# A change to a kernel

A Trainium2 kernel in Tile. Each change is traced through the code before it is run; then its result is given, and at the end why.

## The inputs

From the reference program:

~~~python
D_MODEL = 2048
BATCH = 1
SEQ = 256
DEPTH = 1
DEC_BATCH = 8
DEC_SEQ = 16
PAST_LEN = 128
CHUNK = 64
D_POOL = D_MODEL
POOL_WINDOWS = (2, 4, 8, 16)
N_POOL_GROUPS = len(POOL_WINDOWS)
POOL_GROUP = D_POOL // N_POOL_GROUPS
POOL_KEEP = max(POOL_WINDOWS) - 1
D_INNER = 2 * D_MODEL
SSD_HEAD_DIM = 64
SSD_HEADS = D_INNER // SSD_HEAD_DIM
SSD_GROUPS = 8
HEADS_PER_GROUP = SSD_HEADS // SSD_GROUPS
D_STATE = 128
CONV_W = 4
D_CONV = D_INNER + 2 * SSD_GROUPS * D_STATE
SSD_CHUNK = CHUNK
NORM_GROUP = D_INNER // SSD_GROUPS
D_FF = 4 * D_MODEL
N_BRANCH = 2
OFF_POOL = 0
OFF_Z = OFF_POOL + D_POOL
OFF_XBC = OFF_Z + D_INNER
OFF_DT = OFF_XBC + D_CONV
OFF_GATE = OFF_DT + SSD_HEADS
IN_COLS = OFF_GATE + N_BRANCH * D_MODEL
EPS = 1e-6
kernel_name = 'hybrid_pool_ssd_stream_step'
_drawn_inputs = setup_inputs
def setup_inputs(seed: int = 0) -> dict:
    key = jax.random.key(seed)
    ks = jax.random.split(key, 24)
    f32 = jnp.float32
    nrm = lambda k, shape, s: jax.random.normal(k, shape, f32) * s
    dt0 = jnp.exp(jax.random.uniform(ks[9], (DEPTH, SSD_HEADS), f32, math.log(1e-3), math.log(1e-1)))
    return {
        'x_prompt': nrm(ks[0], (BATCH, SEQ, D_MODEL), 1.0),
        'x_sample': nrm(ks[1], (DEC_BATCH, DEC_SEQ, D_MODEL), 1.0),
        'state_pool': nrm(ks[2], (DEPTH, DEC_BATCH, POOL_KEEP, D_POOL), 1.0),
        'state_conv': nrm(ks[3], (DEPTH, DEC_BATCH, CONV_W - 1, D_CONV), 1.0),
        'state_ssm': nrm(ks[4], (DEPTH, DEC_BATCH, SSD_HEADS, SSD_HEAD_DIM, D_STATE), 0.1),
        'w_in': nrm(ks[5], (DEPTH, D_MODEL, IN_COLS), D_MODEL ** -0.5),
        'pool_w': nrm(ks[6], (DEPTH, N_POOL_GROUPS, POOL_GROUP, POOL_GROUP), POOL_GROUP ** -0.5),
        'pool_scale': 1.0 + nrm(ks[7], (DEPTH, D_POOL), 0.1),
        'conv_w': nrm(ks[8], (DEPTH, CONV_W, D_CONV), CONV_W ** -0.5),
        'conv_b': nrm(ks[10], (DEPTH, D_CONV), 0.01),
        'dt_bias': dt0 + jnp.log(-jnp.expm1(-dt0)),
        'a_log': jnp.log(jax.random.uniform(ks[11], (DEPTH, SSD_HEADS), f32, 1.0, 16.0)),
        'd_skip': 1.0 + nrm(ks[12], (DEPTH, SSD_HEADS), 0.1),
        'ssd_norm': 1.0 + nrm(ks[13], (DEPTH, D_INNER), 0.1),
        'w_pool_proj': nrm(ks[14], (DEPTH, D_POOL, D_MODEL), D_POOL ** -0.5),
        'w_ssd_proj': nrm(ks[15], (DEPTH, D_INNER, D_MODEL), D_INNER ** -0.5),
        'w_out': nrm(ks[16], (DEPTH, D_MODEL, D_MODEL), D_MODEL ** -0.5),
        'g_mix_pre': 1.0 + nrm(ks[17], (DEPTH, D_MODEL), 0.1),
        'g_mix_post': 1.0 + nrm(ks[18], (DEPTH, D_MODEL), 0.1),
        'w_up': nrm(ks[19], (DEPTH, D_MODEL, D_FF), D_MODEL ** -0.5),
        'w_down': nrm(ks[20], (DEPTH, D_FF, D_MODEL), D_FF ** -0.5),
        'g_mlp_pre': 1.0 + nrm(ks[21], (DEPTH, D_MODEL), 0.1),
        'g_mlp_post': 1.0 + nrm(ks[22], (DEPTH, D_MODEL), 0.1),
    }
def setup_inputs(seed=0):
    import zlib
    import numpy as np
    out = dict(_drawn_inputs(seed))
    spreads = {}
    factors = {'conv_b': 3.425}
    for name, (base, spread) in spreads.items():
        noise = np.random.default_rng([zlib.crc32(name.encode()), seed]).standard_normal(out[name].shape)
        drawn = base * np.exp(spread * noise) if base else spread * noise
        out[name] = __import__('jax').numpy.asarray(drawn.astype(out[name].dtype))
    for name, factor in factors.items():
        out[name] = (out[name] * factor).astype(out[name].dtype)
    return out
~~~

## The kernel

This version passes the check below. Parts that the changes do not touch are left out, as marked.

~~~python
from contextlib import ExitStack, nullcontext
import concourse.bass as bass
import concourse.tile as tile
from concourse import mybir
F32 = mybir.dt.float32
F32R = mybir.dt.float32r
I32 = mybir.dt.int32
AF = mybir.ActivationFunctionType
ALU = mybir.AluOpType
PSUM = bass.MemoryType.PSUM
DRAM = bass.MemoryType.DRAM
P = 128
T = 384
TP = 256
NB = 8
# ... lines 16 to 19 left out
NH = 64
# ... lines 21 to 26 left out
V_GPRE, V_GMLP, V_PSC, V_CW, V_CB, V_NRM, V_DSK, V_DTB, V_ALOG, V_END = 0, 16, 32, 48, 240, 288, 320, 352, 353, 384
def build(ctx, tc, io):
    nc = tc.nc
    v, s, te, gp, sy = nc.vector, nc.scalar, nc.tensor, nc.gpsimd, nc.sync
    consts = ctx.enter_context(tc.tile_pool(name="consts", bufs=1))
    wpool = ctx.enter_context(tc.tile_pool(name="wpool", bufs=3))
    psum = {}
    def banks(**kinds):
        psum.pop("stack", ExitStack()).close()
        psum["stack"] = ExitStack()
        for kind, n in kinds.items():
            name = f"ps_{kind}{psum.setdefault('turn', 0)}"
            psum[kind] = psum["stack"].enter_context(tc.tile_pool(name=name, bufs=n, space=PSUM, reuse_waits="tile"))
        psum["turn"] += 1
    ctx.callback(lambda: psum["stack"].close())
    banks(mm=4, ss=4)
    dram = ctx.enter_context(tc.tile_pool(name="dram", bufs=1, space=DRAM))
    cst = consts.tile([P, 352], F32, name="cst")
    rt = consts.tile([P, 128], F32, name="rt")
    vec = consts.tile([P, V_END], F32, name="vec")
# ... lines 47 to 52 left out
    def bank(kind, name):
        return psum[kind].tile([P, 512], F32, tag=kind, name=name)
    hold = [None, None]
    def behind(ins):
        return nullcontext() if ins is None else tc.issue_after(ins.ins)
    def wfetch(src, name):
        w = wpool.tile([P, 1024], F32, tag="w", name=f"w_{name}")
        sy.dma_start(w, src)
        return w, name
    def wsplit(f):
# ... lines 63 to 65 left out
        with behind(hold[0]):
            s.activation(h, w, AF.Copy)
        with behind(hold[1]):
            v.tensor_tensor(l, w, h.bitcast(F32), ALU.subtract)
        return h, l
    def wload(src, name):
        return wsplit(wfetch(src, name))
    def mm3(out, wh, wl, xh, xl, first, last):
        te.matmul(out, wh, xh, start=first, stop=False)
        te.matmul(out, wh, xl, start=False, stop=False)
        return te.matmul(out, wl, xh, start=False, stop=last)
    def half(o, q, wl_, rhs):
        h, l = wl_
        for k in range(8):
            i = q * 8 + k
            c = slice(k * P, k * P + P)
# ... lines 82 to 84 left out
    def proj(units, rhs, name):
        o = mmtile(f"pj_{name}")[:, :T]
        for q, src in enumerate(units):
            half(o, q, ready.pop(f"{name}_{q}", None) or wload(src, f"{name}_{q}"), rhs)
        return o
    def newton(pool, ms, shape, name):
# ... lines 91 to 93 left out
        for c in (3.0, 12.0, 768.0):
# ... lines 95 to 99 left out
            v.scalar_tensor_tensor(out=y, in0=a, scalar=c, in1=y, op0=ALU.subtract, op1=ALU.mult)
        v.tensor_scalar(y, y, -1.0 / 8192.0, None, ALU.mult)
        return y
    def rms_bc(pool, sumsq, n, name, after=None, keep=None):
        st = sstile(f"st_{name}")
        for b in range(3):
            te.matmul(st[:, b * 2 : b * 2 + 2], sumsq[:, b * P : b * P + P], ones[:, :2], start=True, stop=True)
        ms = pool.tile([P, 3], F32, tag="ms", name=f"ms_{name}")
        v.tensor_scalar(ms, st[:, 0:6:2], 1.0 / n, EPS, ALU.mult, ALU.add)
        y = newton(pool, ms, [P, 3], name)
        if keep is not None:
# ... lines 111 to 115 left out
        with behind(after):
# ... lines 117 to 119 left out
    chunk = lambda nm: [[dram.tile([P, 512], F32, name=f"{nm}_scr{i}_{b}") for b in range(3)] for i in range(4)]
    pp_scr, ma_scr, gb_scr = chunk("pp"), chunk("ma"), chunk("gb")
# ... lines 122 to 125 left out
    dec_scr = dram.tile([NH, NB], F32, name="dec_scr")
    turn = [0]
    DEPTH = 4
    spare, rawp = [None], [None]
    def split4(w, name):
# ... lines 131 to 135 left out
        s.activation(h, w, AF.Copy)
        v.tensor_tensor(l, w, h.bitcast(F32), ALU.subtract)
        return h, l
    def run(items, far=8):
        units = [x for x in items if isinstance(x, tuple)]
        n = len(units)
        got, hl = [None] * n, [None] * n
        def fetch(i):
            if i < n and units[i][0]:
                got[i] = units[i][0]()
        def prep(i):
            if i < n:
                hl[i] = units[i][1](got[i])
        def begin():
            for i in range(far):
                fetch(i)
            for i in range(DEPTH):
                prep(i)
        def rest():
            i = -1
            for x in items:
                if not isinstance(x, tuple):
                    x()
                    continue
                i += 1
                _, _, mm, post, soon = x
                if mm is None:
                    continue
                fetch(i + far)
                mm(hl[i])
                if soon:
                    post()
                prep(i + DEPTH)
                if not soon:
                    post()
                hl[i] = got[i] = None
        return begin, rest
    nothing = lambda *_: None
    def token_sums(t8, sf, sh, sl, k, wait=False):
        a11, a12 = t8[:, k, :P], t8[:, 4 + k.start : 4 + k.stop, :P]
        a21, a22 = t8[:, k, P:TP], t8[:, 4 + k.start : 4 + k.stop, P:TP]
        f = [sf[:, i, :, :] for i in range(4)]
        v.tensor_tensor(f[0], a22, a21, ALU.subtract)
        v.tensor_tensor(f[3], a11, a12, ALU.subtract)
# ... lines 180 to 192 stand in the diff
        srcs = dict(zip(NAMES, src))
        def add(d, n):
            v.tensor_tensor(raw[d], raw[d], raw[n], ALU.add)
        steps = [
            ("11", True, [(0, at(0, 0)), (7, at(0, 2))], nothing),
            ("12", True, [(8, at(0, 2))], lambda: add("11", "12")),
            ("21", True, [(1, at(4, 0)), (7, at(4, 2))], nothing),
            ("22", True, [(2, sm(3)), (8, at(4, 2))], lambda: add("12", "22")),
            ("11", False, [(4, sm(0))], lambda: add("22", "11")),
            ("12", False, [(6, sm(2))], lambda: add("21", "22")),
            ("22", False, [(5, sm(1))], nothing),
            ("21", False, [(3, at(4, 1))], nothing),
        ]
        begins, ends = {7: 0, 8: 1}, {7: 2, 8: 3}
        out = []
        for j, (kd, load, uses, then) in enumerate(steps):
# ... lines 209 to 215 stand in the diff
                def prep(_, j=j, q=q, kd=kd, hc=hc, then=then):
                    hl = split4(raw[kd][:, hc], f"{nm}_{j}_{q}")
                    if q:
                        then()
                    return hl
                def mm(hl, j=j, q=q, uses=uses, outs=outs):
                    if j == 0 and q == 0:
                        t2.extend(bank(tbank, f"t2_{nm}_{i}") for i in range(2))
                    if q == 0:
                        outs += [t2[r - 7] if r >= 7 else mmtile(f"wd{nm}_{r}") for r, _ in uses]
                    wh, wl = hl
                    for k2 in range(2):
                        k = q * 2 + k2
                        c = slice(k2 * 512, k2 * 512 + 512)
                        for (r, a), o in zip(uses, outs):
                            ah, al = a(k)
                            first = k == 0 and (r < 7 or begins[r] == j)
                            fin = k == 3 and (r < 7 or ends[r] == j)
                            te.matmul(o, ah, wh[:, c], start=first, stop=False)
                            te.matmul(o, ah, wl[:, c], start=False, stop=False)
                            te.matmul(o, al, wh[:, c], start=False, stop=fin)
                def post(j=j, q=q, uses=uses, outs=outs):
                    if q == 0:
                        return
                    for (r, _), o in zip(uses, outs):
                        if r < 7 or ends[r] == j:
                            evict(r, o)
                    extra(j)
                out.append((fetch if load else None, prep, mm, post, False))
        return out
    def outward(pool, tag="ev", bufs=3):
        def go(dst, o, first, name):
            e = pool.tile([P, 512], F32, tag=tag, name=f"ev_{name}", bufs=bufs)
            s.copy(e, o)
            if first:
                gp.dma_start(dst, e)
            else:
                gp.dma_start(dst, e, accum_op=ALU.add)
        return go
    def plain_unit(src, name, lhs, o, opened, first, fin, then):
        def mm(hl):
            if opened is not None:
                o.extend(opened())
            wh, wl = hl
            for k2 in range(2):
                c = slice(k2 * 512, k2 * 512 + 512)
                for b in range(3):
                    ah, al = lhs(k2, b)
                    te.matmul(o[b], ah, wh[:, c], start=first and k2 == 0, stop=False)
                    te.matmul(o[b], ah, wl[:, c], start=False, stop=False)
                    te.matmul(o[b], al, wh[:, c], start=False, stop=fin and k2 == 1)
        return (lambda: wfetch(src, name), lambda w: split4(*w), mm, then, False)
    def moving(o, units, lhs, tail, done):
        nk = len(lhs)
        def mm(b, wh, wl, k, k2):
            t = slice(b * P, b * P + P)
            c = slice(k2 * 512, k2 * 512 + 512)
# ... lines 273 to 276 left out
        n = len(units)
        for kp in range(n - tail):
            wh, wl = wload(*units[kp])
            for k2 in range(2):
                for b in range(3):
                    mm(b, wh, wl, kp * 2 + k2, k2)
        w = [wload(*units[kp]) for kp in range(n - tail, n)]
        for b in range(3):
            for i, (wh, wl) in enumerate(w):
                for k2 in range(2):
                    mm(b, wh, wl, (n - tail + i) * 2 + k2, k2)
            done(b)
    win = io["w_in"]
    def in_units(i):
        return [win[i, 0], win[i, 1]]
    main = ExitStack()
    small = main.enter_context(tc.tile_pool(name="small", bufs=1, side="right"))
    xgp = main.enter_context(tc.tile_pool(name="xgp", bufs=1, side="right"))
# ... lines 295 to 297 left out
    pha = ExitStack()
    pa = pha.enter_context(tc.tile_pool(name="pha", bufs=2, reuse_waits="tile"))
    def xload(lo, hi):
        for k in range(lo, hi):
            x = pa.tile([P, T], F32, name=f"x{k}", bufs=1)
            sy.dma_start(x, io["xT"][k])
            xr.append(x)
    def xsplit(lo, hi):
        for k in range(lo, hi):
# ... lines 307 to 309 left out
            g1 = vec[:, V_GPRE + k : V_GPRE + k + 1]
            s.activation(h, x, AF.Copy, scale=g1)
            v.scalar_tensor_tensor(out=l, in0=x, scalar=g1, in1=h.bitcast(F32), op0=ALU.mult, op1=ALU.subtract)
            xg.append((h, l))
    gp.dma_start(vec, io["vec"])
    warm = pa.tile([P, 512], mybir.dt.bfloat16, name="warm", bufs=1)
    gp.memset(warm, 0.0)
    wt = mmtile("warm_o")
    for _ in range(NWARM):
# ... lines 319 to 322 left out
    for c in (slice(0, 512), slice(512, 1024)):
        sy.dma_start(w[:, c], win[1, 0][:, c])
        xload(len(xr), len(xr) + 4)
        s.activation(h[:, c], w[:, c], AF.Copy)
        v.tensor_tensor(l[:, c], w[:, c], h[:, c].bitcast(F32), ALU.subtract)
    w0 = h, l
# ... lines 329 to 337 left out
    half(ps, 0, w0, xg)
# ... lines 339 to 346 left out
    sy.dma_start(cst[:, :C_MASK], io["cst"][:, :C_MASK])
    sy.dma_start(cst2, io["cst"][:, C_MASK:])
# ... lines 349 to 357 left out
    s.copy(rstd, rms_bc(pa, acc, DM, "x", keep=rt[:, :3]))
    pha.close()
    def dt_phase(pb):
        ps = proj(in_units(0), xg, "dt")
        n64 = lambda nm: pb.tile([NH, T], F32, name=nm)
        dtb = vec[:NH, V_DTB : V_DTB + 1]
        alog = vec[:NH, V_ALOG : V_ALOG + 1]
        nA = pb.tile([NH, 1], F32, name="nA")
        s.activation(nA, alog, AF.Exp)
        raw, ab, e, t1, t2, q = (n64(x) for x in ("raw", "ab", "e", "t1", "t2", "q"))
        v.tensor_tensor(raw, ps[:NH], rstd[:NH], ALU.mult)
        s.activation(ab, raw, AF.Abs, bias=dtb)
        s.activation(e, ab, AF.Exp, scale=-1.0)
# ... lines 371 to 378 left out
        v.tensor_scalar(raw, raw, dtb, 0.0, ALU.add, ALU.max)
        dt, cum = n64("dt"), n64("cum")
        v.scalar_tensor_tensor(out=dt, in0=q, scalar=2.0, in1=raw, op0=ALU.mult, op1=ALU.add)
        dta, we, dtw = n64("dta"), n64("we"), n64("dtw")
        v.tensor_scalar(dta, dt, nA, -1.0, ALU.mult, ALU.mult)
        v.tensor_tensor_scan(cum, cst2[:NH, C_SCAN - C_MASK : C_SCAN - C_MASK + T], dta, 0.0, ALU.mult, ALU.add)
        sy.dma_start(cum_scr, cum)
        nb = n64("nb")
        tot = pb.tile([NH, 1], F32, name="tot")
        v.tensor_tensor(tot, cum[:, 127:128], cum[:, 255:256], ALU.add)
        v.tensor_scalar(nb[:, :P], cum[:, :P], cum[:, 127:128], -1.0, ALU.subtract, ALU.mult)
        v.tensor_scalar(we[:, :P], cum[:, :P], tot, -1.0, ALU.subtract, ALU.mult)
        v.tensor_scalar(we[:, P:TP], cum[:, P:TP], cum[:, 255:256], -1.0, ALU.subtract, ALU.mult)
        cs = cum[:, TP:].rearrange("h (b t) -> h b t", b=NB)
        last = cs[:, :, TS_ - 1 : TS_]
        v.tensor_tensor(
            we[:, TP:].rearrange("h (b t) -> h b t", b=NB), last.to_broadcast([NH, NB, TS_]), cs, ALU.subtract
        )
        s.activation(we, we, AF.Exp)
        v.tensor_tensor(dtw, dt, we, ALU.mult)
        s.activation(nb[:, TP:], cum[:, TP:], AF.Exp)
        dec = pb.tile([NH, NB], F32, name="dec")
        s.activation(dec, last.squeeze(2), AF.Exp)
        sy.dma_start(dec_scr, dec)
        sy.dma_start(decb, dec_scr.partition_broadcast(P))
        srcs = [cum[:, i * P : i * P + P] for i in range(3)] + [dt[:, i * P : i * P + P] for i in range(3)]
        srcs += [dtw[:, i * P : i * P + P] for i in range(3)] + [nb[:, :P], nb[:, TP:]]
        for r in range(2):
            part = srcs[r * 8 : r * 8 + 8]
            o = sstile(f"tk{r}")
            for i, a in enumerate(part):
                te.transpose(o[:, i * NH : i * NH + NH], a, ident[:NH, :NH])
            v.tensor_copy(
                tok[:, r * 8 : r * 8 + len(part), :].rearrange("p a h -> p (a h)"), o[:, : len(part) * NH]
            )
# ... lines 414 to 420 stand in the diff
    temp = {}
    tstack = ExitStack()
    pc1 = tstack.enter_context(tc.tile_pool(name="phc", bufs=1, reuse_waits="tile"))
    pc2 = tstack.enter_context(tc.tile_pool(name="phc2", bufs=2, reuse_waits="tile"))
    pbufs = []
    for i in range(2):
# ... lines 427 to 465 stand in the diff
        bf = pbufs[k % 2]
        pv = bf[:, 15:271]
        sv = bf[:, 271:].rearrange("p (b t) -> p b t", b=NB)
        made = []
        def scaled():
            v.tensor_tensor(pv, ps[:, :TP], rstd[:, :TP], ALU.mult)
            v.tensor_tensor(
                sv[:, :, 15:],
                ps[:, TP:].rearrange("p (b t) -> p b t", b=NB),
                rstd[:, TP:].rearrange("p (b t) -> p b t", b=NB),
                ALU.mult,
            )
        def windows():
            stg = pc2.tile([P, 9, 15], F32, tag="stg", name=f"pstg{k}")
            s.copy(stg[:, 0, :], bf[:, 256:271])
            s.copy(stg[:, 1:, :], sv[:, :, 16:])
            gp.dma_start(io["new_pool"][k], stg)
            cur, sh = bf, 1
            while sh < w:
                nx = pc2.tile([P, 519], F32, tag="win", name=f"win{k}_{sh}")
                lo = 2 * sh - 1
                v.tensor_tensor(nx[:, lo:], cur[:, lo:], cur[:, lo - sh : 519 - sh], ALU.add)
                cur, sh = nx, sh * 2
            d = pc2.tile([P, T], F32, tag="d", name=f"d{k}")
            made.append(d)
            v.scalar_tensor_tensor(
                out=d[:, :TP], in0=cur[:, 15:271], scalar=1.0 / w, in1=pv, op0=ALU.mult, op1=ALU.subtract
            )
            v.scalar_tensor_tensor(
                out=d[:, TP:].rearrange("p (b t) -> p b t", b=NB),
                in0=cur[:, 271:].rearrange("p (b t) -> p b t", b=NB)[:, :, 15:],
                scalar=1.0 / w,
                in1=sv[:, :, 15:],
                op0=ALU.mult,
                op1=ALU.subtract,
            )
            rc = cst2[:, C_RC - C_MASK + gi * 16 : C_RC - C_MASK + gi * 16 + 16]
            v.tensor_tensor(d[:, :16], cur[:, 15:31], rc, ALU.mult)
            v.tensor_tensor(d[:, :16], d[:, :16], pv[:, :16], ALU.subtract)
        def high():
            h = m1.tile([P, T], F32R, tag=f"dh{k4}", name=f"dh{k}", bufs=1)
            l = m1.tile([P, T], F32R, tag=f"dl{k4}", name=f"dl{k}", bufs=1)
            s.activation(h, made[0], AF.Copy)
            dd[gi][k4] = (h, l)
        def low():
            h, l = dd[gi][k4]
            v.tensor_tensor(l, made[0], h.bitcast(F32), ALU.subtract)
        return scaled, windows, high, low
    def map_mm(gi, hf, h, l):
        outs = []
        for n2 in range(2):
            o = bank("pl" if "pl" in psum else "mm", f"pw{gi * 4 + hf * 2 + n2}")[:, :T]
            for k in range(4):
                c = slice((n2 * 4 + k) * P, (n2 * 4 + k + 1) * P)
                mm3(o, h[:, c], l[:, c], dd[gi][k][0], dd[gi][k][1], k == 0, k == 3)
            outs.append(o)
        return outs
    def map_post(gi, hf, outs):
        for n2, o in enumerate(outs):
            n = gi * 4 + hf * 2 + n2
            ah = m1.tile([P, T], F32R, tag=f"ah{n % 8}", name=f"ah{n}")
            al = m1.tile([P, T], F32R, tag=f"al{n % 8}", name=f"al{n}")
            sc = vec[:, V_PSC + n : V_PSC + n + 1]
            s.activation(ah, o, AF.Copy, scale=sc)
            v.scalar_tensor_tensor(out=al, in0=o, scalar=sc, in1=ah.bitcast(F32), op0=ALU.mult, op1=ALU.subtract)
            A[n] = (ah, al)
    def pool_units(k):
        ps, stages = [], []
        out = []
        for q in range(2):
            def mm(hl, q=q):
                if q == 0:
                    ps.append(mmtile(f"pj_p{k}")[:, :T])
                    stages.extend(pool_post(k, ps[0]))
                half(ps[0], q, hl, xg)
            out.append((lambda q=q: wfetch(win[1 + k, q], f"p{k}_{q}"), lambda w: split4(*w), mm, nothing, False))
        return out + [lambda i=i: stages[i]() for i in range(4)]
    def map_units(gi):
        out = []
        for hf in range(2):
            outs = []
            def mm(hl, hf=hf, outs=outs):
                outs += map_mm(gi, hf, *hl)
            def post(hf=hf, outs=outs):
# ... lines 550 to 623 stand in the diff
        def keep(w, name=name):
            ready[name] = wsplit(w)
        units.append((lambda src=src, name=name: wfetch(src, name), keep, None, None, False))
    begin, rest = run(units)
    begin()
# ... lines 629 to 635 stand in the diff
    late = main.enter_context(tc.tile_pool(name="late", bufs=1, side="right"))
    tok = late.tile([P, 11, NH], F32, name="tok")
    decb = late.tile([P, NH, NB], F32, name="decb")
    with tc.tile_pool(name="phdt", bufs=1, reuse_waits="tile") as pdt:
        dt_phase(pdt)
    with tc.tile_pool(name="phd", bufs=2, reuse_waits="tile") as pd, tc.tile_pool(
        name="phd1", bufs=1, reuse_waits="tile"
    ) as pd1:
        bst = []
        for i in range(2):
            b = pd1.tile([P, 4, 2, P], F32R, name=f"bst{i}")
            gp.memset(b.bitcast(F32), 0.0)
            bst.append(b)
        cst_ = pd1.tile([P, 48, 9, 3], F32, name="cstate")
        gp.dma_start(cst_, io["state_conv"])
        cbuf = []
        for i in range(3):
            b = pd1.tile([P, 24, 19], F32, name=f"cbuf{i}")
            gp.memset(b[:, 0, :3], 0.0)
            cbuf.append(b)
        seg = lambda a: a.rearrange("p (b t) -> p b t", b=24)
        ncv = [0]
        def conv(ui, c, tag, nb):
            ps = proj(in_units(ui), xg, f"x{c}")
            b = cbuf[ncv[0] % 3]
            ncv[0] += 1
            v.tensor_tensor(b[:, :, 3:], seg(ps), seg(rstd), ALU.mult)
            s.copy(b[:, 16:, :3], cst_[:, c, 1:])
            s.copy(b[:, 1:16, :3], b[:, 0:15, 16:])
            s.copy(cst_[:, c], b[:, 15:, 16:])
            a = pd.tile([P, T], F32, tag="cacc", name=f"cacc{c}")
            w = lambda j: vec[:, V_CW + c * 4 + j : V_CW + c * 4 + j + 1]
# ... lines 668 to 673 left out
            s.activation(o, a, AF.Silu, bias=vec[:, V_CB + c : V_CB + c + 1])
            return o
        for g in range(G):
# ... lines 677 to 680 left out
            for j in range(4):
                xs.append(conv(u0 + 2 + j, g * 4 + j, "xs", 6))
# ... lines 683 to 685 left out
            for j in range(4):
# ... lines 687 to 690 left out
                zs.append(z)
# ... lines 692 to 695 left out
            s.copy(Bk.rearrange("p b n -> p (b n)"), tr[:, :TP])
            Bhl = pd.tile([P, 2, P], F32R, tag="Bhl", name=f"Bhl{g}", bufs=1)
            s.activation(Bhl[:, 0, :], tr[:, TP:T], AF.Copy)
            v.tensor_tensor(Bhl[:, 1, :], tr[:, TP:T], Bhl[:, 0, :].bitcast(F32), ALU.subtract)
            bscr = b_scr[g]
            sy.dma_start(bscr, Bhl.bitcast(F32))
            bs = bst[g % 2]
            for p4 in range(4):
                for h2 in range(2):
                    sy.dma_start(
# ... lines 706 to 709 left out
            v.tensor_tensor(
                Cm,
                CT[:, TP:].unsqueeze(1).to_broadcast([P, 2, P]),
# ... lines 713 to 716 left out
            for sb, t0, c0, n in ((0, 0, 0, 256), (1, P, 256, P), (2, TP, T, P)):
# ... lines 718 to 723 left out
            for j in range(4):
                nm = f"{g}_{j}"
                h0 = g * 8 + j * 2
                j2 = j % 2
                if j2 == 0:
                    hs = pd.tile([P, NB, 2 * P], F32, tag="hs", name=f"hs{nm}")
                    sy.dma_start(hs, io["ssm"][g * 2 + j // 2])
                    xhl = pd.tile([P, 2, 2, P], F32R, tag="xhl", name=f"xhl{nm}", bufs=1)
                cbc = pd.tile([P, 2, T], F32, tag="cbc", name=f"cbc{nm}")
                sy.dma_start(cbc, cum_scr[h0 : h0 + 2, :].partition_broadcast(P))
                tr = sstile(f"trx{nm}")
# ... lines 735 to 737 left out
                xdt = pd.tile([P, 3, P], F32, tag="xdt", name=f"xdt{nm}")
                xdw = pd.tile([P, 3, P], F32, tag="xdw", name=f"xdw{nm}")
                for o, i in ((xdt, 3), (xdw, 6)):
                    v.tensor_tensor(
                        o.rearrange("p b (h q) -> p b h q", h=2),
                        tv,
                        tok[:, i : i + 3, h0 : h0 + 2].unsqueeze(3).to_broadcast([P, 3, 2, 64]),
                        ALU.mult,
                    )
                s.activation(xhl[:, 0, j2, :], xdw[:, 2, :], AF.Copy)
                v.tensor_tensor(xhl[:, 1, j2, :], xdw[:, 2, :], xhl[:, 0, j2, :].bitcast(F32), ALU.subtract)
                E = pd.tile([P, 2, 512], F32, tag="E", name=f"E{nm}")
                for hh in range(2):
                    s.activation(
                        E[:, hh, P:TP], cbc[:, hh, P:TP], AF.Exp, bias=tok[:, 9, h0 + hh : h0 + hh + 1]
                    )
                    for b, e0 in enumerate((0, TP, T)):
                        v.tensor_scalar(
                            E[:, hh, e0 : e0 + P],
                            cbc[:, hh, b * P : b * P + P],
                            tok[:, b, h0 + hh : h0 + hh + 1],
                            0.0,
                            ALU.subtract,
# ... lines 761 to 763 left out
                s.activation(E[:, :, TP:], E[:, :, TP:], AF.Exp)
                v.tensor_tensor(E, E, cbm.unsqueeze(1).to_broadcast([P, 2, 512]), ALU.mult)
                yi = sstile(f"yi{nm}")
# ... lines 767 to 775 left out
                yis = pd.tile([P, P], F32, tag="yis", name=f"yis{nm}")
                v.tensor_tensor(
                    yis.rearrange("p (h q) -> p h q", h=2),
                    yi[:, :P].rearrange("p (h q) -> p h q", h=2),
                    tok[:, 10, h0 : h0 + 2].unsqueeze(2).to_broadcast([P, 2, 64]),
                    ALU.mult,
                )
                Y = sstile(f"Y{nm}")
                for sb, e0, c0, n in ((0, 0, 0, TP), (1, TP, P, P), (2, T, TP, P)):
# ... lines 785 to 793 left out
                te.matmul(Y[:, TP:T], yis, ident, start=False, stop=True, skip_group_check=True)
                x = xs[j]
                v.scalar_tensor_tensor(
                    out=x,
                    in0=x,
                    scalar=vec[:, V_DSK + g * 4 + j : V_DSK + g * 4 + j + 1],
# ... lines 800 to 806 left out
                else:
                    q = pd.tile([P, T], F32, tag="ysq", name=f"ysq{nm}", bufs=1)
                    s.activation(q, zs[j], AF.Square)
                    gp.tensor_tensor(ssum, ssum, q, ALU.add)
                pp = sstile(f"pp{nm}")
                for b in range(2):
                    te.matmul(pp[:, :P], xdw[:, b, :], Bk[:, b, :], start=b == 0, stop=b == 1)
                pe = pd.tile([P, P], F32, tag="pe", name=f"pe{nm}")
                s.copy(pe, pp[:, :P])
                gp.dma_start(io["new_ssm_p"][g * 4 + j], pe)
                if j2 == 1:
                    qd = g * 2 + j // 2
                    xscr = x_scr[qd]
                    sy.dma_start(xscr, xhl.bitcast(F32))
                    xst = pd.tile([P, 4, 2 * P], F32R, tag="xst", name=f"xst{nm}", bufs=1)
                    for p4 in range(4):
                        sy.dma_start(
# ... lines 824 to 826 left out
                    v.tensor_tensor(
                        hs.rearrange("p b (h q) -> p b h q", h=4),
                        hs.rearrange("p b (h q) -> p b h q", h=4),
                        decb[:, h0 - 2 : h0 + 2, :]
                        .rearrange("p h b -> p b h")
                        .unsqueeze(3)
                        .to_broadcast([P, NB, 4, 64]),
                        ALU.mult,
                    )
                    for r in range(4):
                        su = sstile(f"su{nm}_{r}")
# ... lines 838 to 841 left out
                    gp.dma_start(io["new_ssm_s"][qd], hs)
            def finish(after, g=g, zs=zs, ssum=ssum):
                bc = rms_bc(pd, ssum, 512, f"g{g}", after)
                for j in range(4):
                    i = g * 4 + j
                    v.scalar_tensor_tensor(
                        out=zs[j], in0=zs[j], scalar=vec[:, V_NRM + i : V_NRM + i + 1], in1=bc, op0=ALU.mult, op1=ALU.mult
                    )
                    gp.dma_start(a_scr[i], zs[j])
            if g == G - 1:
                finish(None)
        gp.dma_start(io["new_conv"], cst_)
    for nb in range(2):
        o = [mmtile(f"gb{nb}_{b}") for b in range(3)]
        def gated(b):
            t = late.tile([P, 512], F32, tag="gbt", name=f"gbt{nb}_{b}", bufs=2)
            s.activation(t, o[b], AF.Sigmoid, scale=rt[:, b : b + 1])
# ... lines 859 to 862 left out
    mp = mpool.enter_context(tc.tile_pool(name="mp", bufs=1, side="right", reuse_waits="tile"))
    ms_ = []
    with tc.tile_pool(name="phe", bufs=1, reuse_waits="tile") as pe1, tc.tile_pool(name="phe2", bufs=2, reuse_waits="tile") as pe2:
# ... lines 866 to 874 left out
        def merge_pair(p, sink):
            def load(r):
                a = pe2.tile([P, 512], F32, tag="sv", name=f"sv{p}_{r}", bufs=4)
                gp.dma_start(a, seven[p][r])
                return a
# ... lines 880 to 913 left out
        for nb in range(4):
# ... lines 915 to 939 left out
    res = ctx.enter_context(tc.tile_pool(name="res", bufs=1, reuse_waits="tile"))
# ... lines 941 to 944 left out
    x1_pool = x1_hold.enter_context(tc.tile_pool(name="x1p", bufs=1, reuse_waits="tile"))
# ... lines 946 to 962 left out
    with tc.tile_pool(name="phf", bufs=1, side="right", reuse_waits="tile") as pf, tc.tile_pool(
        name="phf2", bufs=2, side="right", reuse_waits="tile"
    ) as pf2:
        hm = pf.tile([P, 3, DM], F32, name="hm")
        st = pf.tile([P, 3, 4], F32, name="st1")
        ys = []
        for nb in range(4):
# ... lines 970 to 996 left out
    pga = pga_hold.enter_context(tc.tile_pool(name="pga", bufs=1, side="right", reuse_waits="tile"))
    xs2 = []
    for k in range(KD):
# ... lines 1000 to 1004 left out
        g1 = vec[:, V_GMLP + k : V_GMLP + k + 1]
# ... lines 1006 to 1008 left out
    with tc.tile_pool(name="phn", bufs=1, side="right", reuse_waits="tile") as pn, tc.tile_pool(
        name="phn2", bufs=2, side="right", reuse_waits="tile"
    ) as pn2:
        st = pn.tile([P, 3, 4], F32, name="st2")
# ... lines 1013 to 1025 left out
    pg = ctx.enter_context(tc.tile_pool(name="phg", bufs=1, reuse_waits="tile"))
    t8 = pg.tile([P, 8, T], F32, name="t8")
    sf = pg.tile([P, 4, 2, P], F32, name="sf")
    sh = pg.tile([P, 4, 4, P], F32R, name="sh")
    sl = pg.tile([P, 4, 4, P], F32R, name="sl")
    raws = ExitStack()
    rawp[0] = raws.enter_context(tc.tile_pool(name="phr", bufs=4, reuse_waits="tile"))
# ... lines 1033 to 1050 left out
    def up_units(c8, hh, skip=0):
        out = []
        for f8 in range(skip, 8):
            f = c8 * 8 + f8
            ps = []
            for q in range(2):
# ... lines 1057 to 1060 left out
                def post(f=f, f8=f8, q=q, ps=ps):
                    if q:
                        hh.append(up_evict(f, ps[0]))
# ... lines 1064 to 1067 left out
    def down_units(c8, p, hh):
        nm = f"{c8}_{p}"
# ... lines 1070 to 1083 left out
    def begin_last():
        raws.close()
        fin = ctx.enter_context(tc.tile_pool(name="fin", bufs=1, reuse_waits="tile"))
        for p in range(2):
            ac.append([fin.tile([P, 512], F32, name=f"ac{p}_{i}") for i in range(9)])
# ... lines 1089 to 1099 left out
    def enter_last():
# ... lines 1101 to 1103 left out
        lp = ctx.enter_context(tc.tile_pool(name="lastp", bufs=1, side="right", reuse_waits="tile"))
        tail["lp2"] = ctx.enter_context(tc.tile_pool(name="lastp2", bufs=2, side="right", reuse_waits="tile"))
# ... lines 1106 to 1132 left out
    def last_units(hh):
        out = []
        for nb in range(4):
# ... lines 1136 to 1145 left out
            for kp in range(4):
# ... lines 1147 to 1159 left out
                def post(nb=nb, kp=kp, o=o):
                    if nb < 2 and kp == 1:
                        merge(nb)
                    if nb < 3 and kp == 3:
                        last_done(nb, range(3), o)
# ... lines 1165 to 1182 left out
    units = up_units(0, hs_[0], 1)
# ... lines 1184 to 1189 left out
    fetch, prep, mm, post, soon = last[0]
# ... lines 1191 to 1198 left out
    begin, rest = run(units)
# ... lines 1200 to 1208 left out
    same = (i[:, None] // TS_) == (i[None, :] // TS_)
# ... lines 1210 to 1235 left out
def kernel(**inputs):
# ... lines 1237 to 1248 left out
    vec = np.zeros((P, V_END), np.float32)
# ... lines 1250 to 1293 left out
    io = {k: nc.dram_tensor(k, x.shape, F32, kind="ExternalInput").ap() for k, x in d.items()}
    for k, shp in outs.items():
        io[k] = nc.dram_tensor(k, shp, F32, kind="ExternalOutput").ap()
# ... lines 1297 to 1314 left out
~~~

## The check

Each version is built for the chip and then run in the instruction-level simulator with its race detector on. The run must end, and the outputs must be finite and agree with the reference within bounds. A version can fail by a data race, a semaphore race, a deadlock, NaN or inf, wrong values, a read of memory that it has not written, or a refusal by the build. The simulator fills memory that was never written with NaN and refuses most reads of bytes that still belong to an earlier tile. Tile gives a tile its slot at its first write; tiles of one tag take their slots in the order in which the code first writes them, while other ready work may be reordered; a deadlock over slots is found when the kernel is built. The race detector takes semaphore waits and drains, with what follows from them, as order. Queue order serves between TensorE's matmuls and transposes, except in the row-tile case below; on another engine it does not order a compute instruction's write after an earlier compute instruction's read, whatever the distance. It also counts as data races, when nothing orders them, two engines on one PSUM bank and 32-partition quadrant, reads included; two matmuls from different row tiles of one tiling mode into one bank and quadrant; and two Pool instructions in which different Q7 cores both read or both write the same 16 partitions, the cores being counted from each operand's start partition. A wait on an engine's compute instruction covers its earlier compute instructions. Most reads of SBUF or PSUM bytes last written under another tensor's name are refused, padding included.

## Change 1, to the kernel above

~~~diff
--- before.py
+++ after.py
@@ -180,13 +180,12 @@
         v.tensor_tensor(f[3], f[3], f[0], ALU.add)
         v.tensor_tensor(f[2], a11, a21, ALU.subtract)
         v.scalar_tensor_tensor(out=f[1], in0=f[0], scalar=-1.0, in1=a11, op0=ALU.mult, op1=ALU.subtract)
+        if wait:
+            return
         s.activation(sh[:, :, k, :], sf, AF.Copy)
-        low = lambda: v.tensor_tensor(sl[:, :, k, :], sf, sh[:, :, k, :].bitcast(F32), ALU.subtract)
-        if wait:
-            return low
-        low()
+        v.tensor_tensor(sl[:, :, k, :], sf, sh[:, :, k, :].bitcast(F32), ALU.subtract)
     NAMES = ("11", "12", "22", "21")
-    def fast_units(nm, src, tok, sums, tbank, evict, extra=nothing):
+    def fast_units(nm, src, tok, sums, tbank, evict, extra=nothing, ahead=None):
         raw, t2 = {}, []
         at = lambda k0, b: lambda k: tok(k0 + k, b)
         sm = lambda i: lambda k: [sums[0][:, i, k, :], sums[1][:, i, k, :]]
@@ -209,7 +208,9 @@
             outs = []
             for q in range(2):
                 hc = slice(q * 1024, q * 1024 + 1024)
-                def fetch(kd=kd, q=q, hc=hc):
+                def fetch(j=j, kd=kd, q=q, hc=hc):
+                    if j == 0 and q == 0 and ahead is not None:
+                        ahead()
                     if q == 0:
                         raw[kd] = rawp[0].tile([P, 2048], F32, tag="raw", name=f"raw{nm}_{kd}")
                     sy.dma_start(raw[kd][:, hc], srcs[kd][:, hc])
@@ -414,7 +415,7 @@
     m1_hold = ExitStack()
     m1 = m1_hold.enter_context(tc.tile_pool(name="m1", bufs=1, reuse_waits="tile"))
     spare[0] = m1
-    m1_away = outward(m1, bufs=2)
+    m1_away = outward(m1, bufs=3)
     dd = [[None] * 4 for _ in range(4)]
     A = [None] * KD
     xsum = [m1.tile([P, 4, 4, P], F32R, name=f"xs{i}") for i in "hl"]
@@ -427,39 +428,57 @@
         b = pc1.tile([P, 519], F32, name=f"pbuf{i}")
         gp.memset(b[:, :15], 0.0)
         pbufs.append(b)
-    def begin_half(kb):
-        temp["pst"] = pc1.tile([P, 8, NB, 15], F32, tag="pst", name=f"pst{kb}")
-        gp.dma_start(temp["pst"], io["state_pool"][:, kb * 8 : kb * 8 + 8])
-        st = ExitStack()
-        px = st.enter_context(tc.tile_pool(name=f"px{kb}", bufs=1, reuse_waits="tile"))
-        x8 = px.tile([P, 8, T], F32, name=f"x8_{kb}")
-        sf = px.tile([P, 4, 2, P], F32, name=f"xsf{kb}")
-        gp.dma_start(x8, io["xT"][kb * 8 : kb * 8 + 8].rearrange("k p t -> p k t"))
-        def scale(ks):
-            for k in ks:
-                g1 = vec[:, V_GPRE + kb * 8 + k : V_GPRE + kb * 8 + k + 1]
-                s.activation(x8[:, k, :], x8[:, k, :], AF.Copy, scale=g1)
-        def open_raw():
-            st.close()
-            temp["raws"] = ExitStack()
-            rawp[0] = temp["raws"].enter_context(tc.tile_pool(name=f"m1r{kb}", bufs=4, reuse_waits="tile"))
-        lows = []
-        sums = lambda lo: lows.append(token_sums(x8, sf, *xsum, slice(lo, lo + 2), wait=True))
-        return [
-            lambda: scale((0, 4)),
-            lambda: scale((1, 5)),
-            lambda: sums(0),
-            lambda: (lows[0](), scale((2, 6))),
-            lambda: scale((3, 7)),
-            lambda: sums(2),
-            lambda: (lows[1](), open_raw()),
+    rawp[0] = tstack.enter_context(tc.tile_pool(name="m1r", bufs=4, reuse_waits="tile"))
+    def x_sums(kb):
+        parts = []
+        def load():
+            for i in range(2):
+                t = rawp[0].tile([P, 2048], F32, tag="raw", name=f"x4_{kb}_{i}")
+                x4 = t[:, : 4 * T].rearrange("p (k t) -> p k t", k=4)
+                sf = t[:, 4 * T :].rearrange("p (i k t) -> p i k t", i=4, k=1)
+                for hf in range(2):
+                    k0 = kb * 8 + hf * 4 + i * 2
+                    sy.dma_start(x4[:, hf * 2 : hf * 2 + 2, :], io["xT"][k0 : k0 + 2].rearrange("k p t -> p k t"))
+                parts.append((x4, sf))
+        def scale(i):
+            for hf in range(2):
+                for k in range(2):
+                    c = V_GPRE + kb * 8 + hf * 4 + i * 2 + k
+                    x = parts[i][0][:, hf * 2 + k, :]
+                    s.activation(x, x, AF.Copy, scale=vec[:, c : c + 1])
+        def sums(i, k):
+            x4 = parts[i][0]
+            a11, a12 = x4[:, k, :P], x4[:, 2 + k, :P]
+            a21, a22 = x4[:, k, P:TP], x4[:, 2 + k, P:TP]
+            f = [parts[k][1][:, j, 0, :] for j in range(4)]
+            v.tensor_tensor(f[0], a22, a21, ALU.subtract)
+            v.tensor_tensor(f[3], a11, a12, ALU.subtract)
+            v.tensor_tensor(f[3], f[3], f[0], ALU.add)
+            v.tensor_tensor(f[2], a11, a21, ALU.subtract)
+            v.scalar_tensor_tensor(out=f[1], in0=f[0], scalar=-1.0, in1=a11, op0=ALU.mult, op1=ALU.subtract)
+        def high(i, k):
+            s.activation(xsum[0][:, :, i * 2 + k, :], parts[k][1][:, :, 0, :], AF.Copy)
+        def low(i, k):
+            o = slice(i * 2 + k, i * 2 + k + 1)
+            v.tensor_tensor(xsum[1][:, :, o, :], parts[k][1], xsum[0][:, :, o, :].bitcast(F32), ALU.subtract)
+        both = lambda f, i: lambda: (f(i, 0), f(i, 1))
+        return load, [
+            lambda: scale(0),
+            lambda: (scale(1), both(sums, 0)()),
+            both(high, 0),
+            both(low, 0),
+            both(sums, 1),
+            both(high, 1),
+            both(low, 1),
         ]
-    def end_half():
-        temp["raws"].close()
-        rawp[0] = None
     def history(k):
+        if k > 15:
+            return
+        if k % 2 == 0:
+            temp["pst"] = pc2.tile([P, 2, NB, 15], F32, tag="pst", name=f"pst{k}")
+            gp.dma_start(temp["pst"], io["state_pool"][:, k : k + 2])
         sv = pbufs[k % 2][:, 271:].rearrange("p (b t) -> p b t", b=NB)
-        s.copy(sv[:, :, :15], temp["pst"][:, k % 8])
+        s.copy(sv[:, :, :15], temp["pst"][:, k % 2])
     def pool_post(k, ps):
         gi, k4 = k // 4, k % 4
         w = WINDOWS[gi]
@@ -550,74 +569,104 @@
                 map_post(gi, hf, outs)
             out.append((lambda hf=hf: wfetch(io["pool_w"][gi, hf], f"pw{gi}_{hf}"), lambda w: split4(*w), mm, post, True))
         return out
-    def gate_units(kb):
-        fast = []
+    def fast_gates(kb, ahead=None):
+        out = []
         for p in range(3):
-            fast += fast_units(
+            out += fast_units(
                 f"f{kb}_{p}",
                 [io["w_fast"][kb, p, i] for i in range(4)],
                 lambda k, b: [y[:, b * P : b * P + P] for y in xg[kb * 8 + k]],
                 xsum,
                 "t2",
                 lambda r, o, p=p: m1_away(seven[p][r], o, kb == 0, f"f{kb}_{p}_{r}"),
+                ahead=ahead if p == 0 else None,
             )
-        slow = []
+        return out
+    def pool_products(kb):
+        out = []
+        def drain(nb, o, b):
+            m1_away(pp_scr[nb][b], o[b], kb == 0, f"pp{kb}_{nb}_{b}")
         for nb in range(4):
             o = []
             for kp in range(4):
-                def post(nb=nb, kp=kp, o=o):
-                    if kp == 3:
-                        for b in range(3):
-                            m1_away(pp_scr[nb][b], o[b], kb == 0, f"pp{kb}_{nb}_{b}")
-                slow.append(
-                    plain_unit(
-                        io["w_pp"][nb, kb * 4 + kp],
-                        f"pp{kb}_{nb}_{kp}",
-                        lambda k2, b, kp=kp: [y[:, b * P : b * P + P] for y in A[kb * 8 + kp * 2 + k2]],
-                        o,
-                        (lambda nb=nb: [bank("pl", f"pp{kb}_{nb}_{b}") for b in range(3)]) if kp == 0 else None,
-                        kp == 0,
-                        kp == 3,
-                        post,
-                    )
+                u = plain_unit(
+                    io["w_pp"][nb, kb * 4 + kp],
+                    f"pp{kb}_{nb}_{kp}",
+                    lambda k2, b, kp=kp: [y[:, b * P : b * P + P] for y in A[kb * 8 + kp * 2 + k2]],
+                    o,
+                    (lambda nb=nb: [bank("pl", f"pp{kb}_{nb}_{b}") for b in range(3)]) if kp == 0 else None,
+                    kp == 0,
+                    kp == 3,
+                    nothing,
                 )
-        return fast, slow
-    def spread(fast, slow):
-        n, m = len(fast), len(slow)
-        out = []
-        for i, u in enumerate(slow):
-            out += fast[n * i // m : n * (i + 1) // m] + [u]
+                out.append((2.3, u, [lambda nb=nb, o=o, b=b: drain(nb, o, b) for b in range(3)] if kp == 3 else [], kp == 0))
         return out
-    def pool_items(ks, extra, maps):
-        out = []
-        w0 = h0 = l0 = nothing
+    def pool_groups(ks):
+        out, late_ = [], []
         for k in ks:
             q0, q1, s1, s2, s3, s4 = pool_units(k)
-            out += [q0, w0] + extra[:1]
-            out += maps.get(k, [])
-            out += [q1, h0, s1, lambda k=k: k < 15 and history(k + 1), l0] + extra[1:2]
-            extra = extra[2:]
-            w0, h0, l0 = s2, s3, s4
-        return out + extra, [w0, h0, l0]
-    def half_items(kb, ks, extra, maps):
-        out, rest = pool_items(ks, extra, maps)
-        fast, slow = gate_units(kb)
-        out += fast[:1] + rest[:1] + fast[1:2] + rest[1:2] + fast[2:3] + rest[2:] + fast[3:8]
-        return out + map_units(2 * kb + 1) + spread(fast[8:], slow)
-    FIRST = 4
-    for f in begin_half(0):
-        f()
+            out.append((1, q0, [lambda f=late_[:1]: [g() for g in f]], False))
+            out.append((1, q1, [lambda f=late_[1:2], g=s1, k=k: ([h() for h in f], g(), history(k + 1)), *late_[2:]], False))
+            late_ = [s2, s3, s4]
+        return out, late_
+    def weave(fast, fill):
+        out, queue, credit = [], [], 0
+        fast = list(fast)
+        def put(u):
+            out.append(u)
+            if queue:
+                out.append(queue.pop(0))
+        for weight, u, tasks, tight in fill:
+            credit += weight
+            if u is None:
+                queue += tasks
+            while credit >= 1 and fast:
+                put(fast.pop(0))
+                credit -= 1
+            if u is not None:
+                if tight:
+                    out.extend(queue)
+                    queue.clear()
+                put(u)
+                queue += tasks
+        for u in fast:
+            put(u)
+        return out + queue
+    def with_maps(gi):
+        return [(1, u, [], False) for u in map_units(gi)]
+    def mixed(a, b):
+        out = []
+        for x, y in zip(a, b):
+            out += [x, y]
+        return out + a[len(b) :] + b[len(a) :]
+    FIRST = 6
+    load0, sums0 = x_sums(0)
+    load0()
     history(0)
     for k in range(FIRST):
         ps = early[k] if k < 3 else proj(in_units(1 + k), xg, f"p{k}")
         for f in pool_post(k, ps):
             f()
         history(k + 1)
-    units = half_items(0, range(FIRST, 8), [], {FIRST + 1: map_units(0)})
-    units += [end_half]
-    second = []
-    lazy = lambda i: lambda: (second.extend(begin_half(1) + [lambda: history(8)]) if i == 0 else None, second[-1]() if i == 0 else None, second[i]())
-    units += half_items(1, range(8, 16), [lazy(i) for i in range(7)], {13: map_units(2)})
+        if k == 4:
+            for hf in range(2):
+                map_post(0, hf, map_mm(0, hf, *wload(io["pool_w"][0, hf], f"pw0_{hf}")))
+    for f in sums0:
+        f()
+    head, after = pool_groups(range(FIRST, 8))
+    units = [x for _, u, tasks, _ in head for x in [u, *tasks]]
+    load1, sums1 = x_sums(1)
+    fast0, fast1 = fast_gates(0), fast_gates(1, load1)
+    tiles, after1 = pool_groups(range(8, 12))
+    tiles2, after2 = pool_groups(range(12, 16))
+    pp0, pp1 = pool_products(0), pool_products(1)
+    split = mixed(tiles, pp0[:8])
+    split[-1][2].extend(after1)
+    tiles2[-1][2].extend(after2)
+    tiles2[0][2][:0] = sums1
+    fill = [(6, None, after, False)] + with_maps(1) + split + pp0[8:] + with_maps(2) + tiles2 + [(6, None, [], False)] + with_maps(3) + pp1
+    total = sum(f[0] for f in fill)
+    units += weave(fast0 + fast1, [(f[0] * 96 / total, *f[1:]) for f in fill])
     turn[0] = -sum(isinstance(u, tuple) for u in units) % DEPTH
     turn[0] = -len(units) % DEPTH
     for name, src in (("dt_0", win[0, 0]), ("dt_1", win[0, 1]), ("x32_0", win[17, 0])):
@@ -629,7 +678,6 @@
     with tc.manual_schedule():
         banks(mm=3, t2=2, pl=3)
         rest()
-    end_half()
     tstack.close()
     m1_hold.close()
     banks(mm=4, ss=4)
~~~

### Trace

1. The diff in order.
   - `token_sums`: with `wait` it now returns before writing `sh`/`sl`.
   - `fast_units`: gains `ahead`, called in the fetch of step 0, q 0.
   - `m1_away`: tag "ev" goes from 2 to 3 buffers of 2 KiB.
   - `begin_half`, its `px` pools and `end_half` go. One pool `m1r`, tag "raw", `bufs=4`, tiles `[P, 2048]`, now lives until `tstack.close()`.
   - `x_sums(kb)`: two tiles of tag "raw" (`x4_{kb}_{i}`) hold 4×384 input columns plus 512 columns of `sf`; seven tasks write `xsum`.
   - `history`: a small "pst" tile per two k, in `pc2`.
   - `gate_units`/`half_items` become `fast_gates`, `pool_products`, `pool_groups`, `weave`, `mixed`; `FIRST` goes from 4 to 6.

2. Shapes in `x_sums`. `4 * T` is 1536 and the remaining 512 equals 4·1·128, so both views fit the tile. The loads fill x4 slots 0..3 with k0, k0+1 for each half. `a12 = x4[:, 2 + k]` is therefore the tile four k further on, as `4 + k` was before. `high(i, k)` writes `xsum[0][:, :, i*2+k, :]`; over i, k this gives indices 0..3, all covered. Every `sf` block f0..f3 is written before `high` reads it. No unwritten bytes.

3. `sf` crossing tiles. `sums(i, k)` reads `parts[i][0]` but writes `parts[k][1]`. So each raw tile serves both i values: `x4_1_0` and `x4_1_1` are both still read by `both(low, 1)`, the seventh task. Their release comes only after that task. This matters for slots below.

4. Space. "ev" adds 2048 bytes. "pst" goes from 8·8·15·4 = 3840 bytes to 2·(2·8·15·4) = 1920. The net is about +128 bytes, and `m1r` is 32 KiB as before. The total cannot be formed from the printed lines; growth is negligible.

5. First half's slots. `load0` takes raw tiles #0 and #1; `sums0` is emitted in full before `begin()`. The raw tiles of f0_0 are #2..#5, and #4 needs a slot of the x4 tiles, whose last readers are already behind in code order. Closed by `for f in sums0: f()`.

6. Early map. At k == 4, `map_mm(0, hf, ...)` reads `dd[0][0..3]`, filled by `pool_post` for k = 0..3. `bank` falls back to "mm", as "pl" is not yet in `psum`. Fine.

7. Weave positions. Each p has 8 steps × 2 = 16 units, so fast0 is fast units 0..47 and fast1 is 48..95. Weights: 6 + 2 + (8 + 18.4) + 18.4 + 2 + 8 + 6 + 2 + 36.8 = 107.6, scale 96/107.6 = 0.8922. Cumulative at `pp0[14]` is 50.5 → 45.06, at `pp0[15]` 52.8 → 47.11, after the two maps 54.8 → 48.89, at `tiles2[0]` 55.8 → 49.78. The order there is: pp14, fast45, fast46, pp15, then fast47, map0, map1 (fast47 possibly after map0), fast48, t12q0. The three drains of pp15 are popped by the next three puts, so the queue is empty when `tiles2[0]` adds `sums1`.

8. The continuation, one popped task after each unit (s0..s6 are `sums1`):
   fast49, s0; t12q1, s1; (51.57) fast50, s2; t13q0, s3; (52.46) fast51, s4; t13q1, s5; (53.35) fast52, s6; t14q0.

9. Does `sums1` overwrite `xsum` too early? The last fast0 unit reading `sm` is p 2, step 6, q 1 = fast45; the first in fast1 is step 3 = fast54. The tasks lie between fast49 and fast52. In code order the values are right.

10. Now the slots at `load1`. `fetch(i + far)` with far 8 means it is traced eight units before fast48, with preps emitted through five units before fast48. f0_2's raw "11" has its last use in prep of fast41, "12" in fast43, "22" in fast45, "21" in fast47. fast45 is six units before fast48. So `x4_1_0`, `x4_1_1` and `raw f1_0_11` can take the slots of 11, 12 and 22. `raw f1_0_12`, fetched for fast50, takes the slot of 21: fast47 is six or seven units before fast50, so its prep is already emitted. All four slots are now x4_1_0, x4_1_1, f1_0_11, f1_0_12.

11. Next tile: `raw f1_0_21`, step j = 2, is first fetched for fast52. Which slot can it get? f1_0_11 is needed until step 4 (fast57: split and `add("22", "11")`), f1_0_12 until step 5 (fast59). The only candidates are the two x4_1 tiles, both released by s6 (step 3). So the DMA `sy.dma_start(raw[kd][:, hc], ...)` for fast52 must wait for s6.

12. Where is s6 relative to the consumers of that DMA? Units before fast52 run fast50, t13q0, fast51, t13q1. `prep(i + DEPTH)` with `DEPTH = 4` therefore emits the split of f1_0_21 in the iteration of fast50, and s2 follows that iteration. The split is `s.activation(h, w, AF.Copy)` on ScalarE and `v.tensor_tensor(l, ...)` on VectorE. After it on ScalarE stands s2, `both(high, 0)`; on VectorE stand s3, `both(low, 0)`, then s4, and last s6.

13. Does this close a cycle? The split of f1_0_21 waits for its DMA; the DMA waits for a slot; the slot waits for s6; s6 follows s5, s4, s3 and s2 through the `sf` and `xsum` data; s2 is behind the split on ScalarE, and s6 is behind the split on VectorE. The Trainium skill's PSUM page states that the ScalarE and VectorE queues are strict FIFO, so nothing overtakes at run time. mm(fast52) would also wait for this split.

14. Can the tracer's reordering dissolve it? Were the scheduler free, s2..s6 would be ready while the split was not, and could be placed first. But `rest()` runs under `with tc.manual_schedule():`, whose name says that the written order is kept. Its definition is not printed, so that is the one residual doubt. The removed code had the x sums in their own `px` pool, closed before raw tiles opened, so no raw tile ever waited on them.

15. Other places. `history(16)` returns early. Tags `ah{n%8}` are rewritten by maps(2) only after pp0[15] is emitted. `tstack.close()` now closes `m1r` after `rest()`. In `weave`, pp units opening new "pl" banks are `tight`, flushing pending drains first. Nothing else found.

16. Forecast. Values, shapes and positions of `xsum` writes hold. The one fault is the slot cycle on tag "raw": two of four slots are held by x4_1 tiles whose last reader stands behind the split needing a third weight tile. It does not depend on timing if code order is kept, and it is found at the build as a deadlock over slots.

Verdict before the run: it deadlocks (chance of passing: 12 in 100).

### Result

The version deadlocked.

~~~text
DeadlockException: Deadlock detected!
Tile rawf1_0_21_2904 (needed by I-2905, InstDMACopy from kernel.py::216) is waiting for a slot of tag 'raw' of pool 'm1r' (bufs=4); all of that tag's slots are held by rawf1_0_11_2713, rawf1_0_12_2777, x4_1_0_2707, x4_1_1_2710.
If the tiles on a line above must be live at the same time, raise bufs= for their tag or give some of them another tag.
  line 1345, in kernel: with tile.TileContext(nc) as tc, ExitStack() as ctx:
~~~

## Trying a fix

Steps 11 to 13 found it: rawf1_0_21 needs an x4_1 slot, and sums1 frees none before its split. The seven tasks must follow fast45 and precede fast48, so pp0[14] carries them. Maps also open "pl" banks past queued drains, so they become tight.

~~~diff
--- before.py
+++ after.py
@@ -634,5 +634,5 @@
         return out + queue
     def with_maps(gi):
-        return [(1, u, [], False) for u in map_units(gi)]
+        return [(1, u, [], True) for u in map_units(gi)]
     def mixed(a, b):
         out = []
@@ -664,5 +664,5 @@
     split[-1][2].extend(after1)
     tiles2[-1][2].extend(after2)
-    tiles2[0][2][:0] = sums1
+    pp0[14][2].extend(sums1)
     fill = [(6, None, after, False)] + with_maps(1) + split + pp0[8:] + with_maps(2) + tiles2 + [(6, None, [], False)] + with_maps(3) + pp1
     total = sum(f[0] for f in fill)
~~~

load1 is traced at fast44. s0 follows fast45, the first xsum write s2 follows pp0[15], and the flush before map0 emits the rest with the three drains, all before fast48 fetches rawf1_0_21. Map0 then finds two "pl" banks free. Buffers, item count and space stay unchanged. The risk is a fault that the build never reached, in left-out lines or in the second half. Chance of passing: 80 in 100.

The patched version passed the check.

The pass is of both edits together and bears out that they leave no cycle over slots; by the code, moving `sums1` is what ends the one on tag "raw". It was not run on a chip. It is a cure. Neither edit was tested alone. Given up is the one-task-per-unit spacing where the flush bunches work. "The seven tasks must follow fast45 and precede fast48" is too strict: s0 and s1 write no `xsum`, and by the engine queues only fast50's iteration, which splits fast52's tile, bounds the end.

## Why change 1 failed

The deciding rule is that a tag has `bufs` slots and, once all are taken, the next tile gets one only after an earlier tile's last use, here its last reader. It comes from the code and the message. The kept program order is borne out by the deadlock, since the definition of `manual_schedule` is not printed. Before the change the x sums lived in pool `px`; `open_raw` closed it after the last sum and only then opened the raw pool.

On a chip. The build stops while the instructions are being ordered, so no program exists and nothing reaches a chip.

The trace in hindsight. Steps 11 to 13 decided it, and their positions hold when recounted: total 107.6, factor 0.8922, fast52 four units after fast50. Step 14 rested on the unprinted meaning of `manual_schedule`; the deadlock settles that the written order was not dissolved. Step 14's "no raw tile ever waited on them" is not established: `m1r{kb}` opened after `px` closed, and both have `reuse_waits="tile"`, so a wait on reused memory is possible; the code shows only that all sums were emitted before the pool opened. Step 15 is incomplete: it checks the pp units, but map units also open "pl" banks and were not `tight`. The first unit of `with_maps(2)` takes two of the three "pl" banks while at most one of pp15's three drains stands before it. The message does not name that tag, and the patched version emits those drains first, so the runs do not show whether it would have stopped the build alone.

To carry over. When temporary tiles join the tag of a pipelined weight stream, count that tag's live tiles at each prefetch, and check that the last reader of each temporary is emitted before the prep of the first tile that needs its slot, with the prep lookahead included.
